# A change to a kernel

A Trainium2 kernel in raw Bass. Each change is traced through the code before it is run; then its result is given, and at the end why.

## The inputs

From the reference program:

~~~python
D_MODEL = 1024
BATCH = 1
SEQ = 128
DEPTH = 2
DEC_BATCH = 1
DEC_SEQ = 512
PAST_LEN = 128
GRID_W = 64
N_MIXERS = 2
N_DA = (DEPTH + 1) // 2
N_MLA = DEPTH // 2
DA_HEADS = 8
DA_HEAD_DIM = 64
DA_V_DIM = 2 * DA_HEAD_DIM
MLA_HEADS = 16
MLA_Q_LORA = 512
MLA_KV_LORA = 256
MLA_NOPE = 64
MLA_ROPE = 32
MLA_QK_DIM = MLA_NOPE + MLA_ROPE
MLA_V_DIM = 64
PEER_HEADS = 8
PEER_N_KEYS = 128
PEER_N_EXPERTS = PEER_N_KEYS * PEER_N_KEYS
PEER_KEY_DIM = 256
PEER_HALF = PEER_KEY_DIM // 2
PEER_TOPK = 16
Q_BLOCK = 128
TOK_BLOCK = 128
ROPE_BASE = 10000.0
EPS = 1e-6
kernel_name = "hybrid_diffattn_mla_peer_prefix_dit_step"
~~~

The reference program's inputs, by name, type and shape:

~~~text
x_prompt: float32 [1, 128, 1024]
x_sample: float32 [1, 512, 1024]
cache_da_k: float32 [1, 1, 128, 16, 64]
cache_da_v: float32 [1, 1, 128, 8, 128]
cache_mla_ckv: float32 [1, 1, 128, 256]
cache_mla_kpe: float32 [1, 1, 128, 32]
c: float32 [1, 1024]
c_ctx: float32 [1024]
norm1: float32 [2, 1024]
norm2: float32 [2, 1024]
ada_w: float32 [2, 1024, 6144]
ada_b: float32 [2, 6144]
da_wq: float32 [1, 1024, 1024]
da_wk: float32 [1, 1024, 1024]
da_wv: float32 [1, 1024, 1024]
da_wo: float32 [1, 1024, 1024]
da_q_norm: float32 [1, 64]
da_k_norm: float32 [1, 64]
da_lq1: float32 [1, 64]
da_lk1: float32 [1, 64]
da_lq2: float32 [1, 64]
da_lk2: float32 [1, 64]
da_subln: float32 [1, 128]
mla_wdq: float32 [1, 1024, 512]
mla_qa_norm: float32 [1, 512]
mla_wuq: float32 [1, 512, 1536]
mla_wdkv: float32 [1, 1024, 288]
mla_kv_norm: float32 [1, 256]
mla_wukv: float32 [1, 256, 2048]
mla_q_norm: float32 [1, 96]
mla_k_norm: float32 [1, 96]
mla_wo: float32 [1, 1024, 1024]
peer_wq: float32 [2, 1024, 2048]
peer_keys: float32 [2, 8, 2, 128, 128]
peer_u: float32 [2, 16384, 1024]
peer_v: float32 [2, 16384, 1024]
~~~

## The kernel

This version passes the check below. Parts that the changes do not touch are left out, as marked.

~~~python
from contextlib import ExitStack
import numpy as np
import concourse.bass as bass
from concourse import mybir
F32 = mybir.dt.float32
F32R = mybir.dt.float32r
U32 = mybir.dt.uint32
F16 = mybir.dt.float16
ALU = mybir.AluOpType
ACT = mybir.ActivationFunctionType
AX = mybir.AxisListType.X
P = 128
D = 1024
DC = D // P
TS, TP, TC = 512, 128, 128
T = TS + TP
TK = T + TC
SEG = ((0, 0, TS), (1, TS, T))
EPS = 1e-6
HDA, DDA, VDA = 8, 64, 128
HM, DN, DR, DV = 16, 64, 32, 64
# ... lines 22 to 29 left out
TB = T // P
BT = 24
TD = 3 * P
GB = (3, 4)
GSLOTS = 6
# ... lines 35 to 40 stand in the diff
N_CHUNKS = 28
def mixed(nc, cst, inp, outs, g_dram, x_dram):
    es = ExitStack()
    sems = {}
    def sem(name):
        if name not in sems:
            sems[name] = es.enter_context(nc.semaphore(name))
        return sems[name]
    def sb(stack, name, shape, dt=F32):
        return stack.enter_context(nc.sbuf_tensor(name, shape, dt))
    xT = sb(es, "xT", [P, DC, T])
    hT = sb(es, "hT", [P, DC, T])
    mod = sb(es, "mod", [P, 2, 48, 2])
    ada_b = sb(es, "ada_b", [P, 2, 48])
    c_in = sb(es, "c_in", [P, DC, 2])
    c_silu = sb(es, "c_silu", [P, DC, 2])
# ... lines 57 to 65 left out
    ring = sb(es, "ring", [P, SLOTS, 4096])
    ps = es.enter_context(nc.psum_tensor("ps", [P, 8, 512], F32))
    ones, ident, rot_da, rot_pe = (consts[:, k, :] for k in range(4))
# ... lines 69 to 74 left out
    def chunk_in(e, j):
        e.wait_ge(sem(f"chunk_in{j % SLOTS}"), 16 * (j // SLOTS + 1))
    def load_chunk(sp, ring, j, read):
        if j - SLOTS in read:
            sp.wait_ge(*read[j - SLOTS])
        sp.dma_start(ring[:, j % SLOTS, :], inp["wts"][j]).then_inc(sem(f"chunk_in{j % SLOTS}"), 16)
    def mod_rows(pe, out, w):
        for dc in range(DC):
            mm = pe.matmul(out, c_silu[:, dc, :], w[:, dc, :], start=dc == 0, stop=dc == DC - 1)
        return mm
    def mod_turn(pe, out, rows):
        for nb in range(rows.shape[-1] // P):
            mm = pe.transpose(out[:, 2 * nb:2 * nb + 2], rows[:, nb * P:(nb + 1) * P], ident[0:2, 0:2])
        return mm
    def add_bias(v, l, k0, k1, src):
        return v.tensor_tensor(mod[:, l, k0:k1, :], src.rearrange("p (k c) -> p k c", c=2),
                               ada_b[:, l, k0:k1].unsqueeze(2).to_broadcast([P, k1 - k0, 2]), ALU.add)
    def scale_norm(v, l, half):
        m = mod[:, l, 24 * half + 8:24 * half + 16, :]
        return v.scalar_tensor_tensor(m, m, 1.0, norms[:, 2 * half + l, :].unsqueeze(2).to_broadcast([P, DC, 2]),
                                      ALU.add, ALU.mult)
    def modulation(ring, lam_in, indT, mrow):
        with nc.Block() as block:
            @block.sync
            def _(sp):
                sp.dma_start(c_in[:], inp["c_in"]).then_inc(sem("c_in"), 16)
                for j in range(SLOTS):
                    sp.dma_start(ring[:, j, :], inp["wts"][j]).then_inc(sem(f"chunk_in{j}"), 16)
                for name, t in (("norms", norms), ("gains", gains), ("lam_in", lam_in),
                                ("consts", consts), ("ada_b", ada_b), ("ind", ind), ("iota", iota),
                                ("xT", xT)):
                    sp.dma_start(t[:], inp[name]).then_inc(sem("inputs_in"), 16)
                sp.dma_start(indT[:], inp["indT"]).then_inc(sem("inputs_in"), 16)
                for j in range(SLOTS, J_WQ + 3):
                    load_chunk(sp, ring, j, {j - SLOTS: (sem("ada_mm"), j - SLOTS + 1)})
            @block.tensor
            def _(pe):
                def turn(j):
                    pe.wait_ge(sem("ada_row"), j + 1)
                    mod_turn(pe, ps[:, 6, 8 * j:8 * j + 8], mrow[:, j % 2, :]).then_inc(sem("ada_t"), 1)
                pe.wait_ge(sem("silu"), 1)
                pe.wait_ge(sem("inputs_in"), 16 * 9)
                for j in range(N_FIRST):
# ... lines 118 to 121 left out
                    mod_rows(pe, ps[0:2, 4 + j % 2, :], w).then_inc(sem("ada_mm"), 1)
# ... lines 123 to 126 left out
            def _(act):
                act.wait_ge(sem("c_in"), 16)
                act.activation(c_silu[:], c_in[:], ACT.Silu).then_inc(sem("silu"), 1)
                act.wait_ge(sem("mod_v"), 4)
                act.activation(lam[:, 0:2], lam[:, 0:2], ACT.Exp).then_inc(sem("silu"), 1)
                for j in range(N_FIRST):
                    act.wait_ge(sem("ada_mm"), j + 1)
                    if j >= 2:
                        act.wait_ge(sem("ada_t"), j - 1)
                    act.copy(mrow[:, j % 2, :], ps[0:2, 4 + j % 2, :]).then_inc(sem("ada_row"), 1)
# ... lines 137 to 139 left out
                s = sem("mod_v")
# ... lines 141 to 161 left out
            def _(act):
                for k in on_act:
                    act.activation(sq[:, k, :], xT[:, k, :], ACT.Square).then_inc(sem(n + "sq"), 1)
                act.wait_ge(sem(n + "mm"), 1)
                act.activation(small[:, 0:TB], ps[:, 0:TB, 0], ACT.Sqrt, bias=eps[:], scale=1.0 / D).then_inc(sem(n + "sd"), 1)
                for k in range(DC):
                    for c, a, b in SEG:
                        act.wait_ge(sem(n + "v"), 4 + 2 * k + c)
                        act.activation(hT[:, k, a:b], hT[:, k, a:b], ACT.Identity,
                                       bias=mod[:, l, 24 * half + k, c:c + 1])
            @block.tensor
            def _(pe):
                for j in range(4):
                    pe.wait_ge(sem(n + "pair"), j + 1)
                    for tb in range(TB):
                        mm = pe.matmul(ps[:, tb, 0:1], sq[:, 2 * j, tb * P:(tb + 1) * P], ones[:, 0:1],
                                       start=j == 0, stop=j == 3)
                mm.then_inc(sem(n + "mm"), 1)
                pe.wait_ge(sem(n + "v"), 3)
                for tb in range(TB):
                    mm = pe.matmul(bank2(6)[:, tb * P:(tb + 1) * P], small[:, 8 + tb:9 + tb].to_broadcast([P, P]), ident,
                                   start=True, stop=True)
                mm.then_inc(sem(n + "bc"), 1)
# ... lines 185 to 201 left out
    def diff_qkv(ring, indT, qT, kT, V, rsq, cos, sin, scr, abuf):
        acc = [scr[:, k, 0:512].rearrange("p (c n) -> p c n", c=2) for k in (0, 3)]
        sd_q, sd_k, turned = scr[0:16, 4, :], scr[0:16, 0, :], scr[:, 5, :]
        V_BANKS = (0, 2, 6, 7)
        with nc.Block() as block:
# ... lines 207 to 223 left out
            def _(pe):
                def column_sums(m):
                    pe.wait_ge(sem("ad_acc"), 2 * DC * (m + 1))
                    for nb in range(2):
                        for c in range(2):
                            at = 256 + 4 * (m // 2) + 2 * nb + c
                            mm = pe.matmul(ps[:, 1 + 2 * (m % 2), at:at + 1], acc[m % 2][:, c, nb * P:(nb + 1) * P],
                                           ones[:, 0:1], start=True, stop=True)
                    mm.then_inc(sem("ad_sum"), 1)
# ... lines 233 to 309 left out
                act.wait_ge(sem("ad_sum"), N_MID)
# ... lines 311 to 316 left out
            def _(pool):
                for m in range(N_MID):
                    if m >= 2:
                        pool.wait_ge(sem("ad_acc"), 2 * DC * (m - 1))
                    pool.dma_start(abuf[:, m % 2, :], inp["ada_mid"][m]).then_inc(sem(f"ada_in{m % 2}"), 16)
            @block.vector
            def _(v):
                def weigh(m):
                    s = sem("ad_acc")
# ... lines 326 to 328 left out
                        v.wait_ge(sem("ad_sum"), m - 1)
                    for dc in range(DC):
                        for c in range(2):
                            a, by = acc[m % 2][:, c, :], c_silu[:, dc, c:c + 1]
# ... lines 333 to 362 left out
                v.wait_ge(sem("ad_sum"), N_MID)
                odd = lambda a: a.rearrange("p (a b k) c -> p b a k c", b=2, k=2)
# ... lines 365 to 368 left out
                                    ALU.add).then_inc(sem("mod_v"), 1)
                v.wait_ge(sem("mod_v"), 11)
                scale_norm(v, 0, 1).then_inc(sem("mod_v"), 1)
# ... lines 372 to 375 left out
    def diff_attention(qT, kT, V, rsq, oT, pr, pT, zall):
# ... lines 377 to 379 left out
        with nc.Block() as block:
            @block.sync
            def _(sp):
                sp.wait_ge(sem("stored"), 32)
            @block.tensor
            def _(pe):
                def scores(w):
                    hd, qb = items[w]
                    for c in range(2):
                        q = qT[64 * c:64 * c + 64, hd, qb * P:(qb + 1) * P]
                        k = kT[64 * c:64 * c + 64, hd, :]
                        if w:
                            pe.wait_ge(sem("da_exp"), 2 * (w - 1) + c + 1)
                        if qb < 4:
                            pe.matmul(ps[:, 2 * c, :], q, k[:, 0:TS], start=True, stop=True)
                            mm = pe.matmul(ps[:, 2 * c + 1, 0:TC], q, k[:, T:TK], start=True, stop=True)
                        else:
                            mm = pe.matmul(ps[:, 2 * c, 0:TP], q, k[:, TS:T], start=True, stop=True)
                        mm.then_inc(sem("da_s"), 1)
# ... lines 399 to 425 left out
            def _(v):
# ... lines 427 to 430 left out
                def at(w, k):
# ... lines 432 to 489 left out
    def diff_out(ring, oT, zall, j0, nxt, sq, rinv, hi, lo, wh, wl):
# ... lines 491 to 493 left out
        with nc.Block() as block:
            @block.sync
            def _(sp):
                read = {j0 + c: (sem(n + "wl"), 4 * (c + 1)) for c in range(2)}
                for j in nxt:
                    load_chunk(sp, ring, j, read)
            @block.tensor
            def _(pe):
                def spread(h):
                    if h >= 2:
                        pe.wait_ge(sem("sub_v"), h - 1)
                    for tb in range(TB):
                        at = tb * HDA + h
# ... lines 507 to 509 left out
                for h in range(HDA):
                    pe.wait_ge(sem("sub_sq"), h + 1)
                    for tb in range(TB):
                        at = tb * HDA + h
# ... lines 514 to 532 left out
                    mm.then_inc(sem(n + "mm"), 1)
# ... lines 534 to 540 left out
                        act.wait_ge(sem(n + "mm"), nb - 1)
# ... lines 542 to 557 left out
            def _(v):
# ... lines 559 to 577 left out
                v.scalar_tensor_tensor(rinv[:], z, VDA * EPS, sums, ALU.mult, ALU.add).then_inc(sem("sub_r"), 1)
# ... lines 579 to 585 left out
                for nb in range(DC):
                    v.wait_ge(sem(n + "mm"), nb + 1)
                    for c, a, b in parts:
                        src = ps[:, 2 * (nb % 4) + a // 320, a % 320:a % 320 + b - a]
                        v.scalar_tensor_tensor(xT[:, nb, a:b], src, mod[:, 0, 16 + nb, c:c + 1],
                                               xT[:, nb, a:b], ALU.mult, ALU.add).then_inc(sem(n + "v"), 1)
                    if nb + 2 < DC:
                        rest_w(nb + 2)
    def out_product(l, ring, oT, j0, nxt, hi, lo, wh, wl):
        n = "wo_"
        parts = ((0, 0, 320), (0, 320, TS), (1, TS, T))
        with nc.Block() as block:
            @block.sync
            def _(sp):
                read = {j0 + c: (sem(n + "wl"), 4 * (c + 1)) for c in range(2)}
                for j in nxt:
                    load_chunk(sp, ring, j, read)
            @block.tensor
            def _(pe):
                for nb in range(DC):
                    pe.wait_ge(sem(n + "wl"), nb + 1)
                    if nb >= 4:
                        pe.wait_ge(sem(n + "v"), 3 * (nb - 3))
                    for c in range(DC):
                        if nb == 0:
                            pe.wait_ge(sem(n + "ol"), c + 1)
                        for w, o in ((wh, hi), (wl, hi), (wh, lo)):
                            for half in range(2):
                                mm = pe.matmul(ps[:, 2 * (nb % 4) + half, 0:320], w[:, nb % 2, c, :],
                                               o[:, c, 320 * half:320 * (half + 1)], start=c == 0 and w is wh and o is hi,
                                               stop=c == DC - 1 and o is lo)
                    mm.then_inc(sem(n + "mm"), 1)
            @block.scalar
            def _(act):
                def round_w(nb):
# ... lines 621 to 624 left out
                        act.wait_ge(sem(n + "mm"), nb - 1)
                    w = ring[:, j % SLOTS, :].rearrange("p (c n) -> p c n", c=DC)
                    act.copy(wh[:, nb % 2], w[:, :, (nb % 4) * P:(nb % 4 + 1) * P]).then_inc(sem(n + "wh"), 1)
                round_w(0)
                for c in range(DC):
                    act.copy(hi[:, c, :], oT[:, c, :]).then_inc(sem(n + "oh"), 1)
# ... lines 631 to 633 left out
            def _(v):
                def rest_w(nb):
                    j = j0 + nb // 4
                    v.wait_ge(sem(n + "wh"), nb + 1)
                    w = ring[:, j % SLOTS, :].rearrange("p (c n) -> p c n", c=DC)
# ... lines 639 to 645 left out
                for nb in range(DC):
                    v.wait_ge(sem(n + "mm"), nb + 1)
                    for c, a, b in parts:
                        src = ps[:, 2 * (nb % 4) + a // 320, a % 320:a % 320 + b - a]
                        v.scalar_tensor_tensor(xT[:, nb, a:b], src, mod[:, l, 16 + nb, c:c + 1],
# ... lines 651 to 659 stand in the diff
                sp.dma_start(cos[:], inp["cos_mla"]).then_inc(sem("mla_in"), 16)
                sp.dma_start(sin[:], inp["sin_mla"]).then_inc(sem("mla_in"), 16)
                sp.dma_start(ckvT[:, :, T:TK], inp["cache_ckv"]).then_inc(sem("mla_in"), 16)
                sp.dma_start(kpeT[:, T:TK], inp["cache_kpe"]).then_inc(sem("mla_in"), 16)
                read = {J_WDKV: (sem("cmp_mm"), 3), J_WDQ: (sem("cmp_mm"), 7)}
# ... lines 665 to 668 left out
                sp.dma_start(outs["ckv"], ckvT[:, :, TS:T]).then_inc(sem("stored"), 16)
                sp.wait_ge(sem("cmp_a"), 5)
                sp.dma_start(outs["kpe"], kpeT[:, TS:T]).then_inc(sem("stored"), 16)
# ... lines 672 to 674 left out
            def _(pe):
                def squares(i):
                    which, nb = parts[i]
# ... lines 678 to 683 stand in the diff
                        chunk_in(pe, j)
                    if i >= 2:
                        pe.wait_ge(sem("cmp_a"), evicted[i - 2])
                    w = ring[:, j % SLOTS, :].rearrange("p (c n) -> p c n", c=DC)
# ... lines 688 to 691 left out
                    mm.then_inc(sem("cmp_mm"), 1)
                    if i >= 1 and parts[i - 1] != ("kv", 2):
                        squares(i - 1)
                    if i == 4:
# ... lines 696 to 702 stand in the diff
                    act.wait_ge(sem("cmp_mm"), i + 1)
                    src = bank2(2 * (i % 2))
                    if i == 2:
                        act.copy(kpeT[:, 0:T], bank2(0, T, DR)).then_inc(sem("cmp_a"), 1)
                        act.wait_ge(sem("cmp_a"), 5)
                        act.wait_ge(sem("mla_in"), 80)
                        act.activation(kpe_rot[:], kpeT[:], ACT.Identity, scale=gains[0:DR, 11:12]).then_inc(sem("kpe_a"), 1)
                        act.activation(kpe_sq[:], kpeT[:], ACT.Square).then_inc(sem("kpe_a"), 1)
                        act.wait_ge(sem("cmp_sq"), 2)
                        act.activation(scr[:, 3, :], bank2(6), ACT.Sqrt, bias=eps[:], scale=1.0 / KL).then_inc(sem("cmp_sd"), 1)
                        continue
                    dst = cqT[:, nb, :] if which == "q" else ckvT[:, nb, 0:T]
                    g = 3 + nb if which == "q" else 7 + nb
                    act.activation(dst, src, ACT.Identity, scale=gains[:, g:g + 1]).then_inc(sem("cmp_a"), 1)
                    if i >= 5:
                        act.wait_ge(sem("cmp_sq"), i - 2)
                    elif i in (3, 4):
                        act.wait_ge(sem("cmp_sq"), 2)
# ... lines 721 to 740 stand in the diff
        wq = ring[:, jq % SLOTS, :].rearrange("p (c n) -> p c n", c=4)
        wk = ring[:, jk % SLOTS, 0:2 * GH * DN].rearrange("p (c n) -> p c n", c=2)
        wv = ring[:, jk % SLOTS, 2 * GH * DN:2 * GH * (DN + DV)].rearrange("p (c n) -> p c n", c=2)
        items = [("rope", 0), ("rope", 1)] + [("k", b) for b in range(4)] + [("q", b) for b in range(4)]
        evicted = [2, 4, 7, 10, 13, 16, 19, 22, 25, 28]
        steps = [0, 1, 2, "turn0", 3, "turn1", 4, 5, 6, 7, 8, 9]
        slot = {step: 2 * (k % 2) for k, step in enumerate(steps)}
        cols = lambda kind: TK if kind == "k" else T
        with nc.Block() as block:
            @block.sync
            def _(sp):
                if g == 0:
                    load_chunk(sp, ring, J_GROUP + 3, {J_GROUP: (sem(n + "mm"), 10)})
                else:
                    load_chunk(sp, ring, J_WO1, {})
                    load_chunk(sp, ring, J_WO1 + 1, {J_GROUP + 2: (sem(n + "mm"), 10)})
            @block.tensor
            def _(pe):
                def squares(i):
                    kind, b = items[i]
                    pe.wait_ge(sem(n + "a"), evicted[i])
# ... lines 762 to 765 left out
                def free(k):
                    before = steps[k - 2]
                    if isinstance(before, int):
                        pe.wait_ge(sem(n + "a"), evicted[before])
                    else:
                        pe.wait_ge(sem(n + "turned"), int(before[-1]) + 1)
                def spread(h):
# ... lines 773 to 777 left out
                    product(pe, bank2(6, TK, DQ), indT[:, 1, h, 0:DQ], scr[0:16, 0, :], True, True).then_inc(sem(n + "bc"), 1)
# ... lines 779 to 789 left out
                for k, i in enumerate(steps):
                    at = slot[i]
                    if k >= 2:
                        free(k)
                    if not isinstance(i, int):
                        b = int(i[-1])
                        pe.wait_ge(sem(n + "a"), evicted[b])
                        product(pe, bank2(at), rot_pe, qp[:, b, :], True, True).then_inc(sem(n + "rot"), 1)
# ... lines 798 to 808 left out
                    mm.then_inc(sem(n + "mm"), 1)
# ... lines 810 to 814 left out
                product(pe, bank2(4, T, 16), ind[:, 2, 7, :], cq_ms[:], False, True).then_inc(sem(n + "sq"), 1)
# ... lines 816 to 828 left out
            def _(act):
                act.copy(kT[DN:DQ, :, :], kpe_rot[:].unsqueeze(1).to_broadcast([DR, GH, TK])).then_inc(sem(n + "kpe"), 1)
                for i, (kind, b) in enumerate(items):
                    m, at = cols(kind), slot[i]
                    act.wait_ge(sem(n + "mm"), i + 1)
# ... lines 834 to 853 left out
            def _(v):
                w = sem(n + "w")
                for b in range(2):
                    turned, at = turns[:, b, :], slot[f"turn{b}"]
# ... lines 858 to 875 left out
    def mla_attention(g, qT, kT, V, rsq, oT, pr, pT):
# ... lines 877 to 881 left out
        with nc.Block() as block:
            @block.sync
            def _(sp):
                if g == 0:
                    for name in sorted(sems):
                        if name.startswith("mh_"):
                            sp.sem_clear(sems[name])
            @block.tensor
            def _(pe):
                def scores(w):
                    h, qb = items[w]
                    q, k, b = qT[0:DQ, h, qb * P:(qb + 1) * P], kT[0:DQ, h, :], 2 * (w % 2)
                    if w >= 2:
                        pe.wait_ge(sem(n_ + "exp"), o + w - 1)
                    if qb < 4:
                        pe.matmul(ps[:, b, :], q, k[:, 0:TS], start=True, stop=True)
                        mm = pe.matmul(ps[:, b + 1, 0:TC], q, k[:, T:TK], start=True, stop=True)
                    else:
                        mm = pe.matmul(ps[:, b, 0:TP], q, k[:, TS:T], start=True, stop=True)
                    mm.then_inc(sem(n_ + "s"), 1)
# ... lines 902 to 952 left out
            def _(act):
# ... lines 954 to 962 left out
                def copies(w):
# ... lines 964 to 968 left out
                    act.copy(pT[:, w % 2, 0:n], bank2(4, n)).then_inc(sem(n_ + "pT"), 1)
# ... lines 970 to 982 left out
    def expert_choice(l, w3, pqT, keysT, selT, rows, gates, steps, sc, s2, cand, c2, vals, idxu, posu, idxp, ranks, posh,
                      shift, fs, first, eq, tabs, sel, mrow):
# ... lines 985 to 989 left out
        one1 = w3[:].rearrange("p (b t n) -> p b t n", b=2, t=16)
        iota_ps = ps[:, 7, 0:P]
        one2 = pqT[:].rearrange("p b i n -> p b i n")
# ... lines 993 to 1017 stand in the diff
                    dst = g_dram[:, :, r * BT:(r + 1) * BT, :].rearrange("g p t k -> p g (t k)")
                    sp.dma_start(dst, stage[:, r % 2].rearrange("p g t k -> p g (t k)")).then_inc(sem(f"gm_out{r % 2}"), 16)
# ... lines 1020 to 1027 stand in the diff
                    j, n = J_PQ[l] + c, 4 * tb + c
                    if tb == 0:
                        chunk_in(pe, j)
                    if n >= 3:
                        pe.wait_ge(sem(n_ + "qa"), n - 2)
                    w = (w3[:] if c == 3 else ring[:, j % SLOTS, :]).rearrange("p (c n) -> p c n", c=DC)
                    for q in range(4):
# ... lines 1035 to 1040 stand in the diff
                    if n == 0:
                        pe.wait_ge(sem("keys_in"), 32 * (l + 1))
                    pe.wait_ge(sem(n_ + "qa"), n + 1)
                    if tb:
                        pe.wait_ge(sem(n_ + "sc"), n - 3)
                    for i in range(4 * c, 4 * c + 4):
                        mm = pe.matmul(ps[:, c, (i % 4) * P:(i % 4 + 1) * P], pqT[:, tb % 2, i, :],
                                       keysT[:, i, :], start=True, stop=True)
                    mm.then_inc(sem(n_ + "s"), 1)
                def turn_sel(tb):
# ... lines 1051 to 1054 left out
                    for k in range(3):
                        src = (sel[:, tb, 0], sel[:, tb, 1], fs[:, tb])[k].rearrange("p h k -> p (h k)")
# ... lines 1057 to 1070 stand in the diff
                    pe.wait_ge(sem("gm_pool"), r + 1)
                    pe.wait_ge(sem("gm_scaled"), r + 1)
                    if r >= 2:
                        pe.wait_ge(sem("gm_g"), r - 1)
                    for t in range(SUB):
# ... lines 1076 to 1100 stand in the diff
                    tb, c = divmod(n, 4)
                    act.wait_ge(sem(n_ + "qm"), n + 1)
                    act.copy(pqT[:, tb % 2, 4 * c:4 * c + 4, :].rearrange("p c n -> p (c n)"),
                             ps[:, 5 + n % 3, :]).then_inc(sem(n_ + "qa"), 1)
                def score(n):
                    tb, c = divmod(n, 4)
                    act.wait_ge(sem(n_ + "s"), n + 1)
                    if tb >= 2 and c == 0:
                        act.wait_ge(sem(n_ + "v"), (tb - 2) * AT_SUB + AT_IDX)
                    act.copy(sc[:, tb % 2, 4 * c:4 * c + 4, :].rearrange("p c n -> p (c n)"), ps[:, c, :])\
                       .then_inc(sem(n_ + "sc"), 1)
                def tables(tb):
                    act.wait_ge(sem(n_ + "v"), tb * AT_SUB + AT_RANKS)
                    for k, src in enumerate((ranks[:], idxp[:, 1:HC:2, 1:17])):
                        act.copy(tabs[:, k], src.unsqueeze(3).to_broadcast([P, HP, 16, 16])).then_inc(sem(n_ + "tab"), 1)
                def late_row(h):
# ... lines 1117 to 1123 stand in the diff
                def evict_sel(tb):
                    act.wait_ge(sem(n_ + "t"), tb + 1)
                    act.copy(selT[:, :, tb * P:(tb + 1) * P], ps[:, 5, 0:3 * P].rearrange("p (k t) -> p k t", k=3))\
                       .then_inc(sem(n_ + "selT"), 1)
                def scaled(r):
                    act.wait_ge(sem("gm_eq"), r + 1)
                    for t in range(DIRECT, DIRECT + SCALED):
                        at = act.activation(one2[:, r % 2, t, :], one2[:, r % 2, t, :], ACT.Identity,
                                            scale=selT[:, 2, r * SUB + t:r * SUB + t + 1])
                    at.then_inc(sem("gm_scaled"), 1)
                def evict_g(r):
# ... lines 1135 to 1138 left out
                    src = ps[:, b:b + 3, :].rearrange("p b (t n) -> p (b t) n", t=4)\
                        .rearrange("p t (g k) -> p t g k", k=NG)
# ... lines 1141 to 1150 stand in the diff
                    if n % 4 == 0 and n >= 8:
                        exps(n // 4 - 2)
                    if n in MATS:
                        tables(MATS.index(n))
                for h in early[4:11]:
                    late_row(h)
                tables(TB - 1)
                for h in early[11:]:
                    late_row(h)
                act.copy(iota_ps, iota[:]).then_inc(sem("gm_iota"), 1)
                evict_sel(0)
                evict_sel(1)
                exps(TB - 1)
                evict_sel(2)
                for r in range(STEPS + 1):
                    if r < STEPS:
# ... lines 1167 to 1174 stand in the diff
                    t0 = r * SUB
                    pool.wait_ge(sem(n_ + "selT"), (t0 + SUB - 1) // P + 1)
                    if r >= 2:
                        pool.wait_ge(sem("gm_mm"), r - 1)
                    for t in range(DIRECT + SCALED, SUB):
                        last = pool.tensor_scalar(one2[:, r % 2, t, :], iota[:], selT[:, 1, t0 + t:t0 + t + 1],
                                                  selT[:, 2, t0 + t:t0 + t + 1], ALU.is_equal, ALU.mult)
                    last.then_inc(sem("gm_pool"), 1)
            @block.vector
            def _(v):
# ... lines 1185 to 1188 left out
                def finish(tb):
                    f = sem(n_ + "f")
                    v.wait_ge(sem(n_ + "exp"), tb + 1)
                    v.tensor_reduce(small[:, HP:2 * HP], fs[:, tb], AX, ALU.add).then_inc(f, 1)
# ... lines 1193 to 1198 left out
                def lookups(tb):
# ... lines 1200 to 1207 left out
                    for e, n in enumerate((128, 64, 32)):
                        v.wait_ge(d, k + 3 + e)
                        v.tensor_tensor(eq4[:, :, :, 0:n], eq4[:, :, :, 0:n], eq4[:, :, :, n:2 * n], ALU.add).then_inc(d, 1)
# ... lines 1211 to 1217 left out
                def choose(tb):
                    q, k = tb % 2, tb * AT_SUB
                    for c in range(4):
# ... lines 1221 to 1227 left out
                        for i in lists:
                            v.match_replace(s2[:, i, :], vals[:, i, 0:8], sc[:, q, i, :], NEG).then_inc(s, 1)
# ... lines 1230 to 1233 left out
                        for i in lists:
                            v.max(vals[:, i, 8:16], s2[:, i, :]).then_inc(s, 1)
                        k += 8
                        done(k)
                        for i in lists:
                            v.max_index(idxu[:, i, 8:16], vals[:, i, 8:16], s2[:, i, :]).then_inc(s, 1)
# ... lines 1240 to 1289 left out
                def gate_step(r):
# ... lines 1291 to 1296 left out
                    v.tensor_tensor(one2[:, r % 2, DIRECT:DIRECT + n],
                                    selT[:, 1, t0 + DIRECT:t0 + DIRECT + n].unsqueeze(2).to_broadcast([P, n, P]),
                                    iota_ps.unsqueeze(1).to_broadcast([P, n, P]), ALU.is_equal).then_inc(sem("gm_eq"), 1)
# ... lines 1300 to 1302 left out
                    v.tensor_tensor(one1[:, r % 2, 0:SUB], selT[:, 0, t0:t0 + SUB].unsqueeze(2).to_broadcast([P, SUB, P]),
                                    iota_ps.unsqueeze(1).to_broadcast([P, SUB, P]), ALU.is_equal)\
# ... lines 1305 to 1308 left out
                v.tensor_copy(first[:], steps[:, 0:2, :].rearrange("p a (s k) -> p a s k", s=16)).then_inc(sem(n_ + "off0"), 1)
                v.wait_ge(sem(n_ + "off0"), 1)
# ... lines 1311 to 1330 stand in the diff
        NI = 2 * P
        flat = hT[:].rearrange("p k n -> p (k n)")
# ... lines 1333 to 1341 left out
        with nc.Block() as block:
            @block.sync
            def _(sp):
                for q in range(2):
                    sp.wait_ge(sem(f"gm_out{q}"), 16 * 8)
                for i in range(N):
                    s = i % 2
                    if i >= 2:
                        sp.wait_ge(sem(n_ + "ul"), NE * (i - 1))
                        sp.dma_start(rawu[:, s, :], inp["u"][l, i]).then_inc(sem(n_ + f"u_in{s}"), 16)
# ... lines 1352 to 1359 left out
                    sp.dma_start(rawv[:, s, :], inp["v"][l, i]).then_inc(sem(n_ + f"v_in{s}"), 16)
                sp.wait_ge(sem(n_ + "acc"), NI - 2)
# ... lines 1362 to 1368 left out
            def _(pool):
                for m in range(NI):
                    b, j = divmod(m, P)
                    if m >= GSLOTS:
                        pool.wait_ge(sem(n_ + "acc"), m - GSLOTS + 1)
                    c = b * P + j
                    pool.indirect_dma_start(out=slots[m % GSLOTS], out_offset=None, in_=inp[f"uv{l}"],
                                            in_offset=bass.IndirectOffsetOnAxis(ap=rows[:, c:c + 1], axis=0))\
                        .then_inc(sem(f"row_in{m % GSLOTS}"), 16)
# ... lines 1378 to 1499 left out
            def _(v):
# ... lines 1501 to 1535 left out
                            v.tensor_scalar(y, x, w, None, ALU.mult).then_inc(sem(n_ + "acc"), 1)
                        else:
                            v.wait_ge(sem(n_ + "acc"), m - 1)
                            v.scalar_tensor_tensor(y, x, w, y, ALU.mult, ALU.add).then_inc(sem(n_ + "acc"), 1)
                    if (2 * n + 2) % P == 0:
                        v.wait_ge(sem(n_ + "acc"), 2 * n + 2)
# ... lines 1542 to 1568 left out
                for dc in range(DC):
                    v.wait_ge(sem(n_ + "yt"), dc + 1)
                    for c, a, b in SEG:
                        v.scalar_tensor_tensor(xT[:, dc, a:b], bank2(2 * ((dc + 3) % 4))[:, a:b], mod[:, l, 40 + dc, c:c + 1],
                                               xT[:, dc, a:b], ALU.mult, ALU.add).then_inc(sem(n_ + "x"), 1)
# ... lines 1574 to 1595 left out
    with es:
        with ExitStack() as st:
# ... lines 1598 to 1601 left out
            with ExitStack() as sa:
# ... lines 1603 to 1606 left out
                with ExitStack() as s2:
                    cos, sin = sb(s2, "cos_da", [P, T]), sb(s2, "sin_da", [P, T])
# ... lines 1609 to 1616 left out
        with ExitStack() as st:
            indT = sb(st, "indT_mla", [16, 2, 8, P])
            with nc.Block() as block:
                @block.sync
                def _(sp):
                    for name in sorted(sems):
                        if name.startswith(("ch_", "gm_", "ex_", "norm", "wo_")):
                            sp.sem_clear(sems[name])
                    sp.dma_start(indT[:], inp["indT"]).then_inc(sem("mla_in"), 16)
                    for j in range(J_WDQ, J_WDQ + 2):
                        load_chunk(sp, ring, j, {})
            with ExitStack() as s2:
                norm(1, 0, sb(s2, "sq_mla", [P, DC, T]))
            with ExitStack() as sa:
                cqT = sb(sa, "cqT", [P, 4, T])
                ckvT = sb(sa, "ckvT", [P, 2, TK])
                kpeT, kpe_sq, kpe_rot = (sb(sa, name, [DR, TK]) for name in ("kpeT", "kpe_sq", "kpe_rot"))
# ... lines 1634 to 1640 stand in the diff
                    with ExitStack() as s2:
                        mla_heads(g, ring, indT, cqT, ckvT, kpe_sq, kpe_rot, cq_ms, qT, kT, V, rsq, cos, sin,
                                  sb(s2, f"scr_m{g}", [16, 2, TK]), sb(s2, f"xk{g}", [P, 2, TK]), hT[:, 4:6, :], hT[:, 6:8, :])
                    with ExitStack() as s2:
                        mla_attention(g, qT, kT, V, rsq, hT, sb(s2, f"pr_m{g}", [P, 3, 1, T]), sb(s2, f"pT_m{g}", [P, 2, T]))
            with ExitStack() as s2:
                out_product(1, ring, hT, J_WO1, range(J_PQ[1], J_PQ[1] + 3), sb(s2, "oh1", [P, DC, T], F32R),
                            sb(s2, "ol1", [P, DC, T], F32R), sb(s2, "woh1", [P, 2, DC, P], F32R),
                            sb(s2, "wol1", [P, 2, DC, P], F32R))
# ... lines 1650 to 1652 left out
            def _(sp):
                sp.wait_ge(sem("stored"), 128)
LAM_INIT = 0.8 - 0.6 * float(np.exp(-0.3 * 0))
OUTS = {"y": (P, DC, T), "da_k": (P, HDA, TP), "da_v": (TP, HDA * VDA), "ckv": (P, 2, TP), "kpe": (DR, TP)}
def rope_tables():
# ... lines 1658 to 1661 left out
    for rows, width, first, d in ((64, T, 0, 64), (DR, TK, 0, DR)):
        cos, sin = np.ones((rows, width), f), np.zeros((rows, width), f)
# ... lines 1664 to 1688 left out
def kernel(**inputs):
# ... lines 1690 to 1695 left out
    wts = [chunked(a["ada_w"][0])[:N_FIRST]]
# ... lines 1697 to 1733 left out
    both = np.zeros((P, P), f)
# ... lines 1735 to 1769 left out
    inp = {k: nc.dram_tensor("in_" + k, arrays["in_" + k].shape, F32, kind="ExternalInput").ap() for k in sent}
# ... lines 1771 to 1781 left out
~~~

## The check

Each version is built for the chip and then run in the instruction-level simulator with its race detector on. The run must end, and the outputs must be finite and agree with the reference within bounds. A version can fail by a data race, a semaphore race, a deadlock, NaN or inf, wrong values, a read of memory that it has not written, or a refusal by the build. The simulator fills memory that was never written with NaN and refuses most reads of bytes that still belong to an earlier tile.

## Change 1, to the kernel above

~~~diff
--- before.py
+++ after.py
@@ -35,6 +35,7 @@
 NEG = -3.0e38
 SLOTS = 3
 N_FIRST, N_MID, N_LATE = 4, 16, 24
+N_CHOICE, N_COMPRESS = 12, 8
 J_WQ, J_WK, J_WV, J_WO0 = 4, 6, 8, 10
 J_PQ = (12, 24)
 J_WDQ, J_WDKV, J_GROUP, J_WO1 = 16, 17, 18, 22
@@ -651,9 +652,10 @@
                                                xT[:, nb, a:b], ALU.mult, ALU.add).then_inc(sem(n + "v"), 1)
                     if nb + 2 < DC:
                         rest_w(nb + 2)
-    def mla_compress(ring, cqT, ckvT, kpeT, kpe_sq, kpe_rot, cq_ms, cos, sin, scr):
+    def mla_compress(ring, cqT, ckvT, kpeT, kpe_sq, kpe_rot, cq_ms, cos, sin, scr, abuf, acc):
         parts = [("kv", nb) for nb in range(3)] + [("q", nb) for nb in range(4)]
         evicted = [2, 4, 5, 7, 9, 11, 13]
+        late = range(N_MID, N_MID + N_COMPRESS)
         with nc.Block() as block:
             @block.sync
             def _(sp):
@@ -678,6 +680,14 @@
                     pe.wait_ge(sem("cmp_a"), evicted[i])
                     product(pe, bank2(4 if which == "q" else 6), ones, scr[:, 1 + i % 2, :], nb == 0,
                             nb == (3 if which == "q" else 1)).then_inc(sem("cmp_sq"), 1)
+                def column_sums(m):
+                    pe.wait_ge(sem("ad_acc"), 2 * DC * (m + 1))
+                    for nb in range(2):
+                        for c in range(2):
+                            at = 256 + 4 * ((m - N_MID) // 2) + 2 * nb + c
+                            mm = pe.matmul(ps[:, 1 + 2 * (m % 2), at:at + 1], acc[:, m % 2, c, nb * P:(nb + 1) * P],
+                                           ones[:, 0:1], start=True, stop=True)
+                    mm.then_inc(sem("ad_sum"), 1)
                 for i, (which, nb) in enumerate(parts):
                     j = J_WDQ if which == "q" else J_WDKV
                     if nb == 0:
@@ -696,7 +706,12 @@
                         pe.wait_ge(sem("kpe_a"), 1)
                         pe.wait_ge(sem("cmp_sd"), 1)
                         product(pe, bank2(6, TK, DR), rot_pe[0:DR, 0:DR], kpe_rot[:], True, True).then_inc(sem("kpe_mm"), 1)
+                    if i >= 1:
+                        pe.wait_ge(sem("cmp_a"), evicted[i - 1])
+                        column_sums(late[i - 1])
                 squares(6)
+                for m in late[6:]:
+                    column_sums(m)
             @block.scalar
             def _(act):
                 for i, (which, nb) in enumerate(parts):
@@ -721,20 +736,55 @@
                     act.activation(scr[:, 1 + i % 2, :], src, ACT.Square).then_inc(sem("cmp_a"), 1)
                 act.wait_ge(sem("cmp_sq"), 6)
                 act.activation(cq_ms[:], bank2(4), ACT.Identity, bias=eps[:], scale=1.0 / QL)
+            @block.gpsimd
+            def _(pool):
+                for m in late:
+                    pool.wait_ge(sem("ad_acc"), 2 * DC * (m - 1))
+                    pool.dma_start(abuf[:, m % 2, :], inp["ada_late"][m - N_MID + N_CHOICE])\
+                        .then_inc(sem(f"ada_in{m % 2}"), 16)
             @block.vector
             def _(v):
+                def weigh(m):
+                    s = sem("ad_acc")
+                    w = abuf[:, m % 2, :].rearrange("p (c n) -> p c n", c=DC)
+                    v.wait_ge(sem(f"ada_in{m % 2}"), 16 * (m // 2 + 1))
+                    v.wait_ge(sem("ad_sum"), m - 1)
+                    for dc in range(DC):
+                        for c in range(2):
+                            a, by = acc[:, m % 2, c, :], c_silu[:, dc, c:c + 1]
+                            if dc == 0:
+                                v.tensor_scalar(a, w[:, dc, :], by, None, ALU.mult).then_inc(s, 1)
+                            else:
+                                v.wait_ge(s, 2 * DC * m + 2 * (dc - 1) + c + 1)
+                                v.scalar_tensor_tensor(a, w[:, dc, :], by, a, ALU.mult, ALU.add).then_inc(s, 1)
                 s = sem("cmp_v")
+                for m in late[0:3]:
+                    weigh(m)
                 v.wait_ge(sem("cmp_sd"), 1)
                 v.reciprocal(scr[:, 3, :], scr[:, 3, :]).then_inc(s, 1)
                 v.wait_ge(s, 1)
                 for nb in range(2):
                     v.tensor_tensor(ckvT[:, nb, 0:T], ckvT[:, nb, 0:T], scr[:, 3, :], ALU.mult).then_inc(s, 1)
                 turned = scr[0:DR, 4:6, :].rearrange("p a n -> p (a n)")[:, 0:TK]
+                weigh(late[3])
+                weigh(late[4])
                 v.wait_ge(sem("kpe_mm"), 1)
                 v.tensor_tensor(turned, bank2(6, TK, DR), sin[0:DR, :], ALU.mult).then_inc(s, 1)
                 v.tensor_tensor(kpe_rot[:], kpe_rot[:], cos[0:DR, :], ALU.mult).then_inc(s, 1)
                 v.wait_ge(s, 5)
                 v.tensor_tensor(kpe_rot[:], kpe_rot[:], turned, ALU.add).then_inc(s, 1)
+                for m in late[5:]:
+                    weigh(m)
+                v.wait_ge(sem("ad_sum"), N_MID + N_COMPRESS)
+                odd = lambda a: a.rearrange("p (a b k) c -> p b a k c", b=2, k=2)
+                k0, k1 = 2 * N_CHOICE, 2 * (N_CHOICE + N_COMPRESS)
+                for b in range(2):
+                    v.tensor_tensor(odd(mod[:, 1, k0:k1, :])[:, b],
+                                    ps[:, 1 + 2 * b, 256:256 + 2 * N_COMPRESS].rearrange("p (a k c) -> p a k c", k=2, c=2),
+                                    odd(ada_b[:, 1, k0:k1].unsqueeze(2).to_broadcast([P, k1 - k0, 2]))[:, b],
+                                    ALU.add).then_inc(sem("mod_v"), 1)
+                v.wait_ge(sem("mod_v"), 16)
+                scale_norm(v, 1, 1).then_inc(sem("mod_v"), 1)
     def mla_heads(g, ring, indT, cqT, ckvT, kpe_sq, kpe_rot, cq_ms, qT, kT, V, rsq, cos, sin, scr, xk, qp, turns):
         n = "mh_"
         jq, jk = J_GROUP + 2 * g, J_GROUP + 2 * g + 1
@@ -993,25 +1043,23 @@
         stage = ring[:, 1:3, 0:GROUPS * BT * NG].rearrange("p b (g t k) -> p b g t k", g=GROUPS, t=BT)
         SUB, DIRECT, SCALED = 12, 2, 6
         STEPS = TD // SUB
-        early, gated = ((range(0, 13), range(13, 20)), (range(20, N_LATE), range(0)))[l]
-        GATED_AT = {3 + 4 * k: h for k, h in enumerate(gated)}
-        LAST_GATED = 7 + 4 * (len(gated) - 1)
+        early = (range(0, N_CHOICE), range(N_CHOICE, N_LATE - N_COMPRESS))[l]
         halves = xT[:].rearrange("p k n -> p (k n)")[:, 0:4096].rearrange("p (s c n) -> p s c n", s=2, c=DC)
         with nc.Block() as block:
             @block.sync
             def _(sp):
                 chunk_in(sp, J_PQ[l])
-                sp.dma_start(w3[:], inp["wts"][J_PQ[l] + 3]).then_inc(sem(f"chunk_in{J_PQ[l] % SLOTS}"), 16)
                 sp.dma_start(keysT[:], inp["keysT"][l]).then_inc(sem("keys_in"), 16)
                 sp.dma_start(steps[:], inp["steps"]).then_inc(sem("keys_in"), 16)
+                sp.dma_start(w3[:], inp["wts"][J_PQ[l] + 3]).then_inc(sem(f"chunk_in{J_PQ[l] % SLOTS}"), 16)
                 sp.dma_start(x_dram, xT[:]).then_inc(sem("x_away"), 16)
                 sp.wait_ge(sem("x_away"), 16 * (l + 1))
                 def half_in(h):
                     if h >= 2:
                         sp.wait_ge(sem("late_mm"), h - 1)
-                    sp.dma_start(halves[:, h % 2].rearrange("p c n -> p (c n)"), inp["ada_late"][h])\
+                    sp.dma_start(halves[:, h % 2].rearrange("p c n -> p (c n)"), inp["ada_late"][h + l * N_COMPRESS])\
                         .then_inc(sem(f"late_in{h % 2}"), 16)
-                for h in [*early, *gated[0:2]]:
+                for h in early:
                     half_in(h)
                 for r in range(STEPS // 2):
                     sp.wait_ge(sem("gm_g"), 2 * (r + 1))
@@ -1020,8 +1068,6 @@
                     if r == STEPS // 2 - 4:
                         for i in range(2):
                             sp.dma_start(ring[:, 0, i * NE * D:(i + 1) * NE * D], inp["u"][l, i]).then_inc(sem(f"ex_u_in{i}"), 16)
-                    if r >= 2 and r % 2 == 0 and 1 + r // 2 < len(gated):
-                        half_in(gated[1 + r // 2])
             @block.tensor
             def _(pe):
                 def project(tb, c):
@@ -1035,6 +1081,8 @@
                         for dc in range(DC):
                             mm = pe.matmul(ps[:, 5 + n % 3, q * P:(q + 1) * P], w[:, dc, q * P:(q + 1) * P],
                                            hT[:, dc, tb * P:(tb + 1) * P], start=dc == 0, stop=dc == DC - 1)
+                        if q == 1 and n:
+                            scores((n - 1) // 4, (n - 1) % 4)
                     mm.then_inc(sem(n_ + "qm"), 1)
                 def scores(tb, c):
                     n = 4 * tb + c
@@ -1057,14 +1105,14 @@
                         mm = pe.transpose(ps[:, 5, k * P:(k + 1) * P], src, ident)
                     mm.then_inc(sem(n_ + "t"), 1)
                 def late_turn(h):
-                    b, at = (4, h - early[0]) if h in early else (6, h - gated[0])
+                    at = h - early[0]
                     pe.wait_ge(sem("late_row"), h + 1)
-                    mod_turn(pe, ps[:, b, 384 + 4 * at:388 + 4 * at], mrow[:, h % 2, :]).then_inc(sem("late_t"), 1)
+                    mod_turn(pe, ps[:, 4, 384 + 4 * at:388 + 4 * at], mrow[:, h % 2, :]).then_inc(sem("late_t"), 1)
                 def late_half(h):
-                    if h not in (early[0], *gated[0:1]):
+                    if h != early[0]:
                         late_turn(h - 1)
                     pe.wait_ge(sem(f"late_in{h % 2}"), 16 * (h // 2 + 1))
-                    mod_rows(pe, ps[0:2, 4 if h in early else 6, 0:256], halves[:, h % 2]).then_inc(sem("late_mm"), 1)
+                    mod_rows(pe, ps[0:2, 4, 0:256], halves[:, h % 2]).then_inc(sem("late_mm"), 1)
                 def gate_step(r):
                     b = 3 * (r % 2)
                     pe.wait_ge(sem("gm_one"), r + 1)
@@ -1076,25 +1124,19 @@
                         mm = pe.matmul(ps[:, b + t // 4, (t % 4) * P:(t % 4 + 1) * P], one1[:, r % 2, t, :],
                                        one2[:, r % 2, t, :], start=True, stop=True)
                     mm.then_inc(sem("gm_mm"), 1)
-                for n in range(4 * TB + 1):
-                    if n < 4 * TB:
-                        project(n // 4, n % 4)
-                    if n:
-                        scores((n - 1) // 4, (n - 1) % 4)
+                for n in range(4 * TB):
+                    project(n // 4, n % 4)
+                scores(TB - 1, 3)
                 for h in early:
                     late_half(h)
                 late_turn(early[-1])
                 for tb in range(3):
                     turn_sel(tb)
-                pe.wait_ge(sem("mod_v"), 14 + 3 * l)
+                pe.wait_ge(sem("mod_v"), 14 + 4 * l)
                 pe.wait_ge(sem(n_ + "sc"), 4 * TB)
                 pe.wait_ge(sem(n_ + "selT"), 3)
                 for r in range(STEPS):
                     gate_step(r)
-                    if r in GATED_AT:
-                        late_half(GATED_AT[r])
-                    if gated and r == LAST_GATED:
-                        late_turn(gated[-1])
             @block.scalar
             def _(act):
                 def query(n):
@@ -1117,7 +1159,7 @@
                     act.wait_ge(sem("late_mm"), h + 1)
                     if h >= 2:
                         act.wait_ge(sem("late_t"), h - 1)
-                    act.copy(mrow[:, h % 2, :], ps[0:2, 4 if h in early else 6, 0:256]).then_inc(sem("late_row"), 1)
+                    act.copy(mrow[:, h % 2, :], ps[0:2, 4, 0:256]).then_inc(sem("late_row"), 1)
                 def exps(tb):
                     act.wait_ge(sem(n_ + "v"), (tb + 1) * AT_SUB)
                     act.activation(fs[:, tb], fs[:, tb], ACT.Exp).then_inc(sem(n_ + "exp"), 1)
@@ -1141,10 +1183,10 @@
                     dst = stage[:, q, :, (r % 2) * SUB:(r % 2 + 1) * SUB, :].rearrange("p g t k -> p t g k")
                     act.copy(dst, src).then_inc(sem("gm_g"), 1)
                 for n in range(4 * TB + 1):
+                    if n:
+                        score(n - 1)
                     if n < 4 * TB:
                         query(n)
-                    if n:
-                        score(n - 1)
                     if n == 4 * TB:
                         for h in early[0:4]:
                             late_row(h)
@@ -1167,8 +1209,6 @@
                         scaled(r)
                     if r:
                         evict_g(r - 1)
-                    if r - 2 in GATED_AT:
-                        late_row(GATED_AT[r - 2])
             @block.gpsimd
             def _(pool):
                 for r in range(STEPS):
@@ -1311,20 +1351,14 @@
                 for tb in range(TB):
                     choose(tb)
                 finish(TB - 1)
-                def late_bias(group, bank):
-                    k0, k1 = 2 * group[0], 2 * group[-1] + 2
-                    v.wait_ge(sem("late_t"), group[-1] + 1)
-                    add_bias(v, 1, k0, k1, ps[:, bank, 384:384 + 2 * (k1 - k0)]).then_inc(sem("mod_v"), 1)
-                late_bias(early, 4)
+                k0 = 2 * (early[0] + l * N_COMPRESS)
+                v.wait_ge(sem("late_t"), early[-1] + 1)
+                add_bias(v, 1, k0, k0 + 2 * len(early), ps[:, 4, 384:384 + 4 * len(early)]).then_inc(sem("mod_v"), 1)
                 if l == 0:
                     v.wait_ge(sem("mod_v"), 13)
                     scale_norm(v, 1, 0).then_inc(sem("mod_v"), 1)
                 for r in range(STEPS):
                     gate_step(r)
-                if l == 0:
-                    late_bias(gated, 6)
-                    v.wait_ge(sem("mod_v"), 15)
-                    scale_norm(v, 1, 1).then_inc(sem("mod_v"), 1)
     def experts(l, rows, gates, hs, ht, Us, Vs, Gt, rawu, rawv, Ws, gbuf, act4):
         n_ = "ex_"
         N = P // NE
@@ -1634,7 +1668,8 @@
                 cq_ms = sb(sa, "cq_ms", [P, T])
                 cos, sin = sb(sa, "cos_mla", [P, TK]), sb(sa, "sin_mla", [P, TK])
                 with ExitStack() as s2:
-                    mla_compress(ring, cqT, ckvT, kpeT, kpe_sq, kpe_rot, cq_ms, cos, sin, sb(s2, "scr_c", [P, 6, T]))
+                    mla_compress(ring, cqT, ckvT, kpeT, kpe_sq, kpe_rot, cq_ms, cos, sin, sb(s2, "scr_c", [P, 6, T]),
+                                 sb(s2, "abuf_c", [P, 2, 2048]), sb(s2, "acc_c", [P, 2, 2, 256]))
                 qT, kT = sb(sa, "qTm", [P, GH, T]), sb(sa, "kTm", [P, GH, TK])
                 V = sb(sa, "Vm", [P, 6, GH * DV])
                 for g in range(2):
~~~

### Trace

1. Hunks in order.
 - (a) New constants `N_CHOICE, N_COMPRESS = 12, 8`.
 - (b) `mla_compress` takes `abuf, acc` and sets `late = range(16, 24)`.
 - (c) PE gains `column_sums`: PSUM banks 1 and 3, columns 256 up, semaphores `ad_acc`, `ad_sum`.
 - (d) PE calls it after each part, and for `late[6:]` at the end.
 - (e) A new gpsimd queue loads `ada_late` into `abuf`, with `ada_in0/1`.
 - (f) DVE gains `weigh`, two bias adds into `mod[:, 1, 24:40]` and `scale_norm(v, 1, 1)`, with `mod_v`.
 - (g) `expert_choice`: `gated` goes, `early` is 0..11 or 12..15, the DRAM index is `h + l * N_COMPRESS`, and the `w3` DMA moves behind the keys.
 - (h) `scores` moves inside `project`; ACT's `score`/`query` order swaps; the `mod_v` wait becomes `14 + 4 * l`.
 - (i) The caller allocates `abuf_c` and `acc_c`.

2. Do the continued counters start where the code assumes? `diff_qkv` runs m = 0..15, so `ad_acc` = 2·8·16 = 256, `ad_sum` = 16, and each `ada_in` = 8·16 = 128. The printed clear takes only `("ch_", "gm_", "ex_", "norm", "wo_")`, and the other printed one takes `mh_`; neither matches. For m=16, `weigh` waits `ada_in0` for 16·9 = 144, exactly the ninth load, and `ad_sum` for 15. `column_sums(16)` waits for 272, which is 256 plus 16 DVE increments. These agree.

3. Can a load overwrite `abuf` while DVE reads it? Pool waits `2 * DC * (m - 1)`: m=16 wants 240 and m=17 wants 256, both already met; m=18 wants 272, so all of `weigh(16)` has finished; m=23 wants 352, so `weigh(21)` has finished. Each load has its own slot semaphore, and a second load of one slot starts only after the first was consumed, so 16 increments cannot mix. The trip m=18 closes it.

4. Can DVE overwrite `acc` while PE reads it? `weigh(m)` waits `ad_sum` ≥ m−1; for m=18 that is 17, meaning `column_sums(16)` has completed. Inside `weigh`, each accumulate waits `2*DC*m + 2*(dc-1) + c + 1`: at m=16, dc=1, c=0 that is 257, the first write of that half; c=1 gives 258. At dc=7, c=1 it is 256+12+2 = 270, the dc=6, c=1 write. The Trainium skill says a same-engine read-after-write on VectorE needs a semaphore; these are those waits.

5. Does the new wait pattern form a cycle between PE, ACT and DVE?
 - DVE does 16 and 17, then 18 needs `column_sums(16)`. PE reaches that at i=1 after `cmp_a` ≥ 2 from ACT's part 0.
 - At i=2 `squares(1)` precedes `column_sums(17)`, so `cmp_sq` = 2 and ACT can issue `cmp_sd`. At i=3 `column_sums(18)` needs `ad_acc` ≥ 304; `weigh(18)` needed only sum 16.
 - DVE then takes `cmp_sd`, the reciprocal, `weigh(19)` (sum ≥ 18, given at i=2) and `weigh(20)` (sum ≥ 19, given at i=3), and waits `kpe_mm`. PE issues that product at i=4 before `column_sums(19)`. Nothing before it waits for `weigh(21)`.
 - i=5 takes 20, i=6 takes 21, whose `weigh` follows `kpe_mm`. The tail takes 22 and 23, with `weigh(22)` needing sum 21 and `weigh(23)` sum 22, each already issued ahead. No cycle.

6. Do the sums collide in PSUM with ACT reading a part? Part i lies in `bank2(2 * (i % 2))`: banks 0,1 for even i, 2,3 for odd. `column_sums(late[i-1])` writes bank `1 + 2*((i-1)%2)`, a bank of part i−1, and is preceded by `pe.wait_ge(sem("cmp_a"), evicted[i - 1])`. For i=3 that is 5, ACT's `kpeT` copy out of bank 0. ACT may then be reading part 3 in banks 2,3 while PE writes bank 1. For m=22 the bank is 1, held by part 6; `squares(6)` waits 13 first. m=23 uses bank 3, part 5, already past 11. No two engines share a bank here.

7. Are the sums' columns overwritten, or an open accumulation spoiled? `bank2` is defined in omitted lines. Its printed use `bank2(6)[:, tb * P:(tb + 1) * P]` over five blocks indicates a flat 640 columns, 512 in the first bank and 128 in the second, so columns 256..271 stay clear. `start=True` clears bits of the whole bank but not data, as the Trainium skill's PSUM page states; each sum is one complete matmul, and part i−1 in that bank is finished while part i accumulates in the other pair. The sums therefore survive until the final read.

8. Do the bias indices match? For m = 16+2a+b, half nb, the column is 256+4a+2nb+c in bank 1+2b, and the DRAM chunk is m−4 = 12+2a+b, so k = 24+4a+2b+nb. `odd(mod[:, 1, 24:40, :])[:, b]` walks k = 24+4a+2b+k'. Both operands are [P,4,2,2], and only one input is PSUM. DVE waits `ad_sum` ≥ 24 before reading; PE then has nothing in banks 1 and 3.

9. `mod_v`: `diff_qkv` ends at 12; `expert_choice(0)` adds a bias (13) and a scale (14). PE's wait is 14. Compress adds two (16), waits 16, scales `mod[:, 1, 32:40]` (17). `expert_choice(1)` adds one: 18 = 14+4. Who needs what: `norm(1, 0)` and `out_product(1)` use k 0..23 from the first choice; the second norm uses 24..39 from compress, in an earlier block; the experts use 40..47 from h=12..15, DRAM 20..23, `k0 = 2*(12+8)` = 40. All 48 are covered.

10. The late counters across the two calls: 12 loads leave `late_in0/1` at 96 each; h=12 waits 16·7 = 112. `late_mm`, `late_row` and `late_t` stand at 12 and h=12 waits 13 on the first two; the last bias waits `late_t` ≥ 16. PSUM columns reach 384+48 = 432. `early[4:11]` and `early[11:]` have seven and one entries for l=0 and none for l=1, after `early[0:4]`. The gated loads, PE turns, ACT rows and DVE bias are all removed together in the printed code.

11. Does moving `scores` into `project` deadlock with ACT's swap? In project n, scores n−1 waits `qa` ≥ n. ACT issued query n−1 in iteration n−1, before score n−1. ACT then waits `s` ≥ n, which PE gives before halves q=2,3, then `qm` ≥ n+1. For n=1: qa 1, s 1, qm 2. For n=9: PE also wants `sc` ≥ 5, given earlier; ACT's score 8 waits for DVE's choice 0, whose needed scores were already copied. The last `scores(4, 3)` needs qa 20, met at n=19. `mm` in `project` remains its q=3 matmul, and `pqT` half reuse is eight trips apart.

12. The moved `w3` DMA still follows `chunk_in(sp, J_PQ[l])`, so the shared slot semaphore counts in order: chunk 15 wants 96. Keys increment `keys_in` twice, 32 per layer, as waited.

13. Space: 16 KiB plus 4 KiB per partition beside `scr_c`'s 15 KiB, all freed before `qT`, `kT`, `V` (20+24+12 = 56 KiB with GH = 8, plus scratch) take the same stack; GH's own line is omitted. The compress phase does not become the peak. The gpsimd DMA touches only DRAM and SBUF, which is legal.

14. No step leaves a fault. The riskiest new access is the column-sum write into a bank ACT was just reading; `pe.wait_ge(sem("cmp_a"), evicted[i - 1])` closes it. The remaining doubt is the omitted layout of `bank2` and omitted clears. The forecast is a pass.

Verdict before the run: it passes the check (chance of passing: 88 in 100).

### Result

The version passed the check. It also gave the right result on a Trainium2 chip.

## Why change 1 passed

A near version failed with a data race:

~~~text
PsumBankConflict: PSUM bank conflict (core 0): Activation READ(ps) and the earlier PE WRITE(ps) both use PSUM bank 1, partitions 0-31, and nothing orders them: the earlier instruction is PE instruction #8245 and engine Activation is only synchronized with PE instructions through #8239.
Prior Instruction I-19901 :  PE Matmult out=[dt.float32@ps_set+775:[[4096, 128], [1, 1]]] in=[dt.float32@consts_set:[[512, 128], [1, 1]], dt.float32@acc_c_set+896:[[1024, 128], [1, 128]]] start_tensor_calc=True stop_tensor_calc=True tile_size=(128, 128) tile_position=(0, 0)  update:S[ad_sum]++1
[cut]
~~~

From that version to this one (the hunks that bear on the fault; 3 others are left out):

~~~diff
--- before.py
+++ after.py
@@ -657,5 +657,4 @@
         evicted = [2, 4, 5, 7, 9, 11, 13]
         late = range(N_MID, N_MID + N_COMPRESS)
-        SUMS = {1: late[0:1], 2: late[1:2], 3: late[2:3], 4: late[3:4], 6: late[4:6]}
         with nc.Block() as block:
             @block.sync
@@ -686,6 +685,6 @@
                     for nb in range(2):
                         for c in range(2):
-                            at = 256 + 4 * (m - N_MID) + 2 * nb + c
-                            mm = pe.matmul(ps[:, 1, at:at + 1], acc[:, m % 2, c, nb * P:(nb + 1) * P],
+                            at = 256 + 4 * ((m - N_MID) // 2) + 2 * nb + c
+                            mm = pe.matmul(ps[:, 1 + 2 * (m % 2), at:at + 1], acc[:, m % 2, c, nb * P:(nb + 1) * P],
                                            ones[:, 0:1], start=True, stop=True)
                     mm.then_inc(sem("ad_sum"), 1)
@@ -708,8 +707,9 @@
                         pe.wait_ge(sem("cmp_sd"), 1)
                         product(pe, bank2(6, TK, DR), rot_pe[0:DR, 0:DR], kpe_rot[:], True, True).then_inc(sem("kpe_mm"), 1)
-                    for m in SUMS.get(i, ()):
-                        column_sums(m)
+                    if i >= 1:
+                        pe.wait_ge(sem("cmp_a"), evicted[i - 1])
+                        column_sums(late[i - 1])
                 squares(6)
-                for m in late[6:8]:
+                for m in late[6:]:
                     column_sums(m)
             @block.scalar
~~~

The weak place is a column sum landing in a bank that ACT is still reading. Parts alternate: even ones in banks 0 and 1, odd ones in banks 2 and 3.

In the near version every sum went to bank 1. Its message writes `ps_set+775`, which is bank 1, column 263, from `acc_c_set+896`: m=17, nb=1, c=1. `SUMS` issued that sum at i=2, behind part 2, which fills the same bank pair, and `squares(1)`. ACT was ordered only through PE #8239, so it could be reading bank 1 on partitions 0-31 while #8245 wrote. The reader is likely `act.copy(kpeT[:, 0:T], bank2(0, T, DR))`; its instruction is not printed.

Now `1 + 2 * (m % 2)` with `late[i - 1]` puts each of the six sums in the loop in the pair of part i−1, and `pe.wait_ge(sem("cmp_a"), evicted[i - 1])` orders it behind ACT's reads there. At i=2 the sum goes to bank 3, and `squares(1)` has already waited for 4. The explicit wait matters at i=3: `squares(2)` is skipped by `parts[i - 1] != ("kv", 2)`, so only the wait for 5 covers the `kpeT` copy. The two tail sums have no wait of their own on `cmp_a`; they follow `squares(6)`, which waits for 13.

The rule, no two engines unordered on one bank and quadrant, stands in the Trainium skill's PSUM page and in the message. The right chip result is a separate run.

The trace in hindsight. The forecast was right. Step 6 decided it, by bank parity and the wait on `evicted[i - 1]`.

Step 1, "PE calls it after each part", is false: `if i >= 1` gives six calls over seven parts, and two more follow in the tail. Step 5, "weigh(18) needed only sum 16", holds for the sum of m=16 but is wrong as a count: `v.wait_ge(sem("ad_sum"), m - 1)` waits for 17, which `column_sums(16)` supplies. The order drawn from it stands. Step 6, "ACT's `kpeT` copy out of bank 0", is incomplete: by the flat layout that step 7 infers, its T = 640 columns run on into bank 1, the bank that the sum of that trip writes.

Step 7 rested on the omitted `bank2` and `product`, step 2 on there being no further clear in the omitted lines, and step 13 on the omitted `GH`. The pass leaves no sign of trouble from any of them in this run.

To carry over. When small matmuls are slipped into spare columns of a PSUM bank that another engine evicts, list for each trip which part holds that bank and which wait covers its eviction, especially on a trip where a helper carrying the usual wait is skipped.
